# A change to a kernel

A Trainium2 kernel in raw Bass. Each change is traced through the code before it is run; then its result is given, and at the end why.

## The inputs

From the reference program:

~~~python
D_MODEL = 2048
BATCH = 1
SEQ = 256
DEPTH = 1
MEM_LEN = 256
HEAD_DIM = 128
D_MIX = D_MODEL
N_MOBA_HEADS = D_MIX // 2 // HEAD_DIM
MOBA_WIDTH = N_MOBA_HEADS * HEAD_DIM
N_MEM_HEADS = 4
MEM_WIDTH = N_MEM_HEADS * HEAD_DIM
POOL_WIDTH = D_MIX - MOBA_WIDTH - MEM_WIDTH
POOL_WINDOWS = (2, 4, 8, 16)
N_POOL_GROUPS = len(POOL_WINDOWS)
POOL_GROUP_DIM = POOL_WIDTH // N_POOL_GROUPS
MOBA_BLOCK = 256
MOBA_TOPK = 3
QUERY_CHUNK = 32
EPS = 1e-6
IN_SIZES = (MOBA_WIDTH, MOBA_WIDTH, MOBA_WIDTH, MOBA_WIDTH,
            POOL_WIDTH, POOL_WIDTH,
            MEM_WIDTH, MEM_WIDTH)
D_IN = sum(IN_SIZES)
IN_OFFSETS = [int(o) for o in np.cumsum(IN_SIZES)[:-1]]
kernel_name = "hybrid_moba_pool_memory_layer"
_drawn_inputs = setup_inputs
def setup_inputs(seed: int = 0) -> dict:
    key = jax.random.key(seed)
    ks = jax.random.split(key, 11)
    f32 = jnp.float32
    x = jax.random.normal(ks[0], (BATCH, SEQ, D_MODEL), f32)
    mem = jax.random.normal(ks[1], (BATCH, MEM_LEN, D_MODEL), f32)
    norm_g = 1.0 + 0.02 * jax.random.normal(ks[2], (DEPTH, D_MODEL), f32)
    mem_norm_g = 1.0 + 0.02 * jax.random.normal(ks[3], (DEPTH, D_MODEL), f32)
    w_in = jax.random.normal(ks[4], (DEPTH, D_MODEL, D_IN), f32) * D_MODEL ** -0.5
    w_mem_kv = jax.random.normal(ks[5], (DEPTH, D_MODEL, 2 * MEM_WIDTH), f32) * D_MODEL ** -0.5
    w_pool = jax.random.normal(ks[6], (DEPTH, N_POOL_GROUPS, POOL_GROUP_DIM, POOL_GROUP_DIM), f32) * POOL_GROUP_DIM ** -0.5
    pool_scale = 1.0 + 0.1 * jax.random.normal(ks[7], (DEPTH, POOL_WIDTH), f32)
    w_out = jax.random.normal(ks[8], (DEPTH, D_MIX, D_MODEL), f32) * D_MIX ** -0.5
    final_norm_g = 1.0 + 0.02 * jax.random.normal(ks[9], (D_MODEL,), f32)
    return {"x": x, "mem": mem, "norm_g": norm_g, "mem_norm_g": mem_norm_g,
            "w_in": w_in, "w_mem_kv": w_mem_kv, "w_pool": w_pool,
            "pool_scale": pool_scale, "w_out": w_out, "final_norm_g": final_norm_g}
def setup_inputs(seed=0):
    import zlib
    import numpy as np
    out = dict(_drawn_inputs(seed))
    spreads = {}
    factors = {'norm_g': 7.001, 'mem_norm_g': 8.0, 'final_norm_g': 2.789}
    for name, (base, spread) in spreads.items():
        noise = np.random.default_rng([zlib.crc32(name.encode()), seed]).standard_normal(out[name].shape)
        drawn = base * np.exp(spread * noise) if base else spread * noise
        out[name] = __import__('jax').numpy.asarray(drawn.astype(out[name].dtype))
    for name, factor in factors.items():
        out[name] = (out[name] * factor).astype(out[name].dtype)
    return out
~~~

## The kernel

This version passes the check below. Parts that the changes do not touch are left out, as marked.

~~~python
from contextlib import ExitStack
import concourse.bass as bass
from concourse import mybir
F32 = mybir.dt.float32
F32R = mybir.dt.float32r
ALU = mybir.AluOpType
ACT = mybir.ActivationFunctionType
AX = mybir.AxisListType
P = 128
D = 2048
S = 256
M = 256
HD = 128
KT = D // P
COLS = 512
NF = COLS // P
TH = S // P
EPS = 1e-6
SCALE = HD ** -0.5
WINDOWS = (2, 4, 8, 16)
PAD = WINDOWS[-1] // 2
MASKED = -3.0e38
WARM_UP = 12
MEM_BLOCKS = 4
TPP = 2
PPG = KT // TPP
RAW = 8
SPLIT = 4
(MK, MV, Q0, Q1, K0, K1, V0, V1, GA0, GA1, U, GP, QM, GM, OUT0) = range(15)
GROUPS = OUT0 + D // COLS
LAST = GROUPS - 1
PIECES = GROUPS * PPG
TOKENS_ON_ROWS = (MV, V0, V1)
CAUSAL_JOBS = {V1: 0, GA0: 1}
MEM_JOB = GM
JOBS = (V1, GA0, GM)
FACTOR = {Q0: SCALE, Q1: SCALE, QM: SCALE, GA0: 0.5, GA1: 0.5, GP: 0.5, GM: 0.5}
BRANCHES = (V1, GA0, GP, GM)
GATES = (GA0, GA1, GP, GM)
def build(nc, x, mem, norm_g, mem_norm_g, w_in, w_mem_kv, w_pool, pool_scale, w_out, final_g, out):
    with ExitStack() as ctx:
        def sb(name, shape, dt=F32, stack=ctx):
            return stack.enter_context(nc.sbuf_tensor(name, shape, dt))
        def sem(name):
            return ctx.enter_context(nc.semaphore(name))
        w_raw = sb("w_raw", [P, RAW, TPP, COLS])
        w_hi = sb("w_hi", [P, SPLIT, TPP, COLS], F32R)
        w_lo = sb("w_lo", [P, SPLIT, TPP, COLS], F32R)
# ... lines 49 to 53 left out
        mem_nat = sb("mem_nat", [P, TH, D], F32, early)
        x_nat = sb("x_nat", [P, TH, D], F32, early)
        early.close()
        yT = sb("yT", [P, KT, 2, S], F32R)
        early = ExitStack()
        memT = sb("memT", [P, KT, 2, S], F32R, early)
# ... lines 60 to 64 left out
        x_res = sb("x_res", [P, TH, D])
# ... lines 66 to 69 left out
        fg = sb("fg", [P, D])
# ... lines 71 to 82 left out
        squares = sb("squares", [P, D], F32, early)
        kept = ExitStack()
        diag = sb("diag", [P, TH, P], F32, kept)
        mem_rstd = sb("mem_rstd", [P, 1, M], F32, kept)
        kept.close()
        end_scaled = sb("end_scaled", [P, TH, COLS], F32, early)
# ... lines 89 to 93 left out
        ident = sb("ident", [P, P])
        mask = sb("mask", [P, P])
        ones = sb("ones", [P, P])
        rows = sb("rows", [2 * KT + NF, P])
        cols = sb("cols", [P, 2 * KT + NF])
        wp = sb("wp", [P, NF, P])
        inv_cnt = sb("inv_cnt", [P, NF, WINDOWS[-1]])
        nmax = sb("nmax", [P, NF, 2])
        sums = sb("sums", [P, NF, 2])
        rsum = sb("rsum", [P, NF, 2])
        ssq_in = sb("ssq_in", [P, 2, TH])
        ms_in = sb("ms_in", [P, 2, TH])
        rstd_in = sb("rstd_in", [P, 2, TH])
        ssq = sb("ssq", [P, TH, D // COLS])
        sst = sb("sst", [P, TH])
        ms = sb("ms", [P, TH])
        rstd = sb("rstd", [P, TH])
        power = sb("power", [P, 2])
        ps = ctx.enter_context(nc.psum_tensor("ps", [P, 8, 512], F32))
        landed = [sem(f"landed{i}") for i in range(RAW)]
        rows_landed = sem("rows_landed")
        wp_landed = sem("wp_landed")
        mem_landed = [sem(f"mem_landed{i}") for i in range(MEM_BLOCKS)]
        x_landed = [sem(f"x_landed{i}") for i in range(TH)]
        fg_landed = sem("fg_landed")
        res_landed = sem("res_landed")
        hi_done = sem("hi_done")
        lo_done = sem("lo_done")
        piece_used = sem("piece_used")
        consts_ready = sem("consts_ready")
        ones_ready = sem("ones_ready")
        pool_self = sem("pool_self")
        rows_turned = sem("rows_turned")
        cols_ready = sem("cols_ready")
        squared = sem("squared")
        ms_ready = sem("ms_ready")
        rstd_ready = sem("rstd_ready")
        table_loaded = sem("table_loaded")
        scaled = sem("scaled")
        diag_ready = sem("diag_ready")
        spread = sem("spread")
        spread_read = sem("spread_read")
# ... lines 136 to 138 left out
        turned_lo = sem("turned_lo")
# ... lines 140 to 157 left out
        summed = sem("summed")
        sq_done = sem("sq_done")
        weighted = sem("weighted")
        half_used = sem("half_used")
        ms2_ready = sem("ms2_ready")
        rstd2_ready = sem("rstd2_ready")
        finished_dve = sem("finished_dve")
        finished_act = sem("finished_act")
        stored = sem("stored")
        dve_self = sem("dve_self")
        def pieces_of(w):
            return w.rearrange("(a t p) (g c) -> g a p t c", t=TPP, p=P, c=COLS)
        kv_dram, in_dram, out_w_dram = pieces_of(w_mem_kv[0]), pieces_of(w_in[0]), pieces_of(w_out[0])
        x_dram = x[0].rearrange("(h p) d -> h p d", p=P)
        out_dram = out[0].rearrange("(h p) d -> h p d", p=P)
        def bank0(g):
            return 4 * (g % 2)
        def halves_of(n):
            if LAST * PPG <= n < LAST * PPG + SPLIT:
                return w_end[:, n % SPLIT, 0], w_end[:, n % SPLIT, 1]
            return w_hi[:, n % SPLIT], w_lo[:, n % SPLIT]
        def pieces_to_split(n):
            ahead = n - (LAST * PPG - SPLIT)
            if ahead < 0:
                return range(n + SPLIT, n + SPLIT + 1)
            return range(min(n + SPLIT + ahead, PIECES), min(n + SPLIT + ahead + 2, PIECES))
        block = ctx.enter_context(nc.Block())
        @block.sync
        def _(sp):
            for a in range(PPG):
                if a < MEM_BLOCKS:
                    c = slice(a * (D // MEM_BLOCKS), (a + 1) * (D // MEM_BLOCKS))
                    sp.dma_start(mem_nat[:, :, c], mem[0, :, c].rearrange("(h p) d -> p h d", p=P)).then_inc(mem_landed[a], 16)
                sp.dma_start(w_raw[:, a], kv_dram[0, a]).then_inc(landed[a], 16)
                if a in (5, 6):
                    sp.dma_start(x_nat[:, a - 5], x_dram[a - 5]).then_inc(x_landed[a - 5], 16)
            sp.dma_start(wp[:, :, :], w_pool[0].rearrange("g c d -> c g d")).then_inc(wp_landed, 16)
            for a in range(PPG):
                sp.wait_ge(lo_done, a + 1)
                sp.dma_start(w_raw[:, a], kv_dram[1, a]).then_inc(landed[a], 16)
            with sp.Fori(0, OUT0 - Q0) as g:
                for a in range(PPG):
                    sp.wait_ge(lo_done, g * PPG + (PPG + a + 1))
                    sp.dma_start(w_raw[:, a], in_dram[bass.ds(g, 1), a].rearrange("g p t c -> p (g t) c")
                                 ).then_inc(landed[a], 16)
            with sp.Fori(0, GROUPS - OUT0) as g:
                for a in range(PPG):
                    sp.wait_ge(lo_done, g * PPG + ((OUT0 - 1) * PPG + a + 1))
                    sp.dma_start(w_raw[:, a], out_w_dram[bass.ds(g, 1), a].rearrange("g p t c -> p (g t) c")
                                 ).then_inc(landed[a], 16)
            for h in range(TH):
                for i in range(3):
                    c = slice(i * COLS, (i + 1) * COLS)
                    sp.wait_ge(finished_dve, 3 * h + i + 1)
                    sp.dma_start(out_dram[h, :, c], x_res[:, h, c]).then_inc(stored, 16)
                sp.wait_ge(finished_act, h + 1)
                sp.dma_start(out_dram[h, :, D - COLS:], end_scaled[:, h]).then_inc(stored, 16)
            sp.wait_ge(stored, 16 * 4 * TH)
# ... lines 216 to 256 left out
        def _(pe):
            def turn_input(nat, i, kts, bank):
                for kt in kts:
                    for h in range(TH):
                        c = kt % 2 * S + h * P
                        t = pe.transpose(ps[:, bank + kt // 2 % 4, c:c + P], nat[:, h, kt * P:(kt + 1) * P], ident[:, :])
                    if kt % 2:
                        t.then_inc(turned, 1)
            def rows_are_features(n, moving):
                hi, lo = halves_of(n)
                g, a = divmod(n, PPG)
                for t in range(TPP):
                    kt = a * TPP + t
                    for f in range(NF):
                        acc = ps[:, bank0(g) + f, :]
                        pe.matmul(acc, hi[:, t, f * P:(f + 1) * P], moving[:, kt], start=(kt == 0),
                                  stop=(kt == KT - 1), skip_group_check=True)
                        m = pe.matmul(acc[:, 0:S], lo[:, t, f * P:(f + 1) * P], moving[:, kt, 0],
                                      start=False, stop=(kt == KT - 1), skip_group_check=True)
                m.then_inc(piece_used, 1)
            def rows_are_tokens(n, stationary, halves=range(TH)):
                hi, lo = halves_of(n)
                g, a = divmod(n, PPG)
                for t in range(TPP):
                    kt = a * TPP + t
                    for h in halves:
                        acc = ps[:, bank0(g) + h, :]
                        tok = slice(h * P, (h + 1) * P)
                        pe.matmul(acc, stationary[:, kt, 0, tok], hi[:, t, :], start=(kt == 0), stop=False)
                        pe.matmul(acc, stationary[:, kt, 0, tok], lo[:, t, :], start=False, stop=False)
                        m = pe.matmul(acc, stationary[:, kt, 1, tok], hi[:, t, :], start=False, stop=(kt == KT - 1))
                return m
# ... lines 289 to 328 left out
            pe.wait_ge(ones_ready, 1)
            for i in range(WARM_UP):
                pe.matmul(ps[:, 1, 0:P], ones[:, :], ones[:, :], start=True, stop=True)
            pe.wait_ge(rows_landed, 48)
            pe.wait_ge(consts_ready, 3)
            pe.transpose(ps[:, 0, 0:2 * KT + NF], rows[:, :], ident[0:2 * KT + NF, 0:2 * KT + NF]).then_inc(rows_turned, 1)
            for b in range(MEM_BLOCKS // 2):
                pe.wait_ge(mem_landed[b], 16)
                turn_input(mem_nat, 0, range(4 * b, 4 * b + 4), 4)
            for n in range(PIECES):
                g, a = divmod(n, PPG)
                if a == 0 and 2 <= g < OUT0 + 2:
                    pe.wait_ge(evacuated, g - 1)
                if a == 0 and g >= OUT0 + 2:
                    pe.wait_ge(summed, g - 1 - OUT0)
                if a == 0 and g - 1 in BRANCHES:
                    pe.wait_ge(att_ready, 2 * (BRANCHES.index(g - 1) + 1))
                if a == 0 and g == Q1:
                    pe.wait_ge(spread_read, 1)
                if a == 0 and g == Q0:
                    pe.wait_ge(turned_lo, KT)
                if g == MK:
                    pe.wait_ge(turned_lo, a + 1)
                if g == MK and a == 0:
                    pe.wait_ge(cols_ready, 1)
                if g == MV and a == 0:
                    pe.wait_ge(turned_lo, KT // 2)
                if g >= OUT0 and a % 2 == 0:
                    pe.wait_ge(y_lo, min(a // 2 + 1, len(GATES)))
                pe.wait_ge(lo_done, n + 1)
                if g == LAST:
                    m = rows_are_tokens(n, yT, range(0, 1))
                    if a == PPG - 1:
                        m.then_inc(half_used, 1)
                elif g >= OUT0:
                    rows_are_tokens(n, yT).then_inc(piece_used, 1)
                elif g in TOKENS_ON_ROWS:
                    rows_are_tokens(n, memT if g == MV else xT).then_inc(piece_used, 1)
                else:
                    rows_are_features(n, memT if g == MK else xT)
                if g == MK and a in (1, 2):
                    pe.wait_ge(mem_landed[a + 1], 16)
                    pe.wait_ge(turned_lo, 2 * a)
                    turn_input(mem_nat, 0, range(4 * a + 4, 4 * a + 8), 4)
                if g == MV and a == 1:
                    pe.wait_ge(turned_lo, KT // 2)
                    pe.wait_ge(diag_ready, 1)
                    for h in range(TH):
                        m = pe.matmul(ps[:, 7, h * P:(h + 1) * P], ones[:, :], diag[:, h], start=True, stop=True)
                    m.then_inc(spread, 1)
                if g == MV and a in (3, 5):
                    if a == 3:
                        pe.wait_ge(evacuated, MK + 1)
                        pe.wait_ge(scaled, 2)
                    else:
                        pe.wait_ge(turned_lo, KT // 2 + 4)
                    turn_input(x_nat, 1, range(4 * (a - 3), 4 * (a - 3) + 8), 0)
                if g in JOBS:
                    if a == 0:
# ... lines 388 to 400 left out
                    for i in range(NF):
                        m = pe.matmul(ps[:, bank0(g + 1) + i, 0:S], wp[:, i, :], u_pad[:, i, PAD:], start=True, stop=True)
                    m.then_inc(mixed, 1)
            for a in range(PPG):
                m = rows_are_tokens(LAST * PPG + a, yT, range(1, 2))
            m.then_inc(half_used, 1)
        @block.scalar
        def _(act):
            def split_hi(n):
                act.wait_ge(landed[n % RAW], 16 * (n // RAW + 1))
                if SPLIT <= n < LAST * PPG:
                    act.wait_ge(piece_used, n - SPLIT + 1)
                elif n == LAST * PPG:
                    act.wait_ge(piece_used, OUT0 * PPG)
                elif n >= LAST * PPG + SPLIT:
                    act.wait_ge(piece_used, n - 2 * SPLIT + 1)
                act.activation(halves_of(n)[0], w_raw[:, n % RAW], ACT.Copy).then_inc(hi_done, 1)
            def square_input(nat, i, h):
                if 2 * i + h:
                    act.wait_ge(squared, 2 * i + h)
                act.activation(squares[:, :], nat[:, h, :], ACT.Square,
                               accum_out=ssq_in[:, i, h:h + 1]).then_inc(squared, 1)
            def turned_to_hi(dst, i, b, bank):
                act.wait_ge(turned, KT // 2 * i + b + 1)
                for kt in (2 * b, 2 * b + 1):
                    gain = (KT if i == 0 else 0) + kt
                    m = act.activation(dst[:, kt, 0], ps[:, bank + b % 4, kt % 2 * S:(kt % 2 + 1) * S], ACT.Copy,
                                       scale=cols[:, gain:gain + 1])
                m.then_inc(turned_hi, 1)
            def exps(g, pair):
                j = 2 * JOBS.index(g) + pair
                act.wait_ge(max_ready, j + 1)
                for f in range(2 * pair, 2 * pair + 2):
                    for h in range(TH):
                        c, w = (h * M, M) if g == MEM_JOB else (h * P, P + h * P)
                        dst = probs_end if g == MEM_JOB else probs
                        m = act.activation(dst[:, f, c:c + w], ps[:, bank0(g + 1) + f, c:c + w], ACT.Exp,
                                           bias=nmax[:, f, h:h + 1], accum_out=sums[:, f, h:h + 1])
                m.then_inc(exp_done, 1)
# ... lines 440 to 448 left out
            def copy_att(g, pair):
                j = JOBS.index(g)
                act.wait_ge(pv_done, 2 * j + pair + 1)
                if g == MEM_JOB:
                    act.wait_ge(y_ready, 2)
                b = bank0(g + 1) + 2 * pair
                act.activation(att[:, min(j, 1), 2 * pair:2 * pair + 2], ps[:, b:b + 2, 0:S],
                               ACT.Copy).then_inc(att_ready, 1)
            act.dma_start(rows[KT:2 * KT, :], mem_norm_g.rearrange("a (r c) -> (a r) c", c=P)).then_inc(rows_landed, 16)
            act.dma_start(rows[0:KT, :], norm_g.rearrange("a (r c) -> (a r) c", c=P)).then_inc(rows_landed, 16)
            act.dma_start(rows[2 * KT:, :], pool_scale.rearrange("a (r c) -> (a r) c", c=P)).then_inc(rows_landed, 16)
            act.wait_ge(ones_ready, 1)
            act.activation(nmax[:, 0, 0:1], ones[:, 0:1], ACT.Exp).then_inc(table_loaded, 1)
            act.wait_ge(cols_ready, 1)
            for b in range(KT // 4):
                turned_to_hi(memT, 0, b, 4)
                split_hi(b)
            for n in range(PIECES):
                g, a = divmod(n, PPG)
                if a == PPG - 1 and g < OUT0 and g not in TOKENS_ON_ROWS:
# ... lines 469 to 472 left out
                        act.wait_ge(y_ready, GATES.index(g - 1) + 1)
                    act.activation(part_b[:, :, :], ps[:, bank0(g):bank0(g) + NF, S:2 * S], ACT.Copy,
                                   scale=FACTOR.get(g, 1.0)).then_inc(part_b_ready, 1)
                if g == MK and a in (1, 2):
                    turned_to_hi(memT, 0, 2 * a + 2, 4)
                    turned_to_hi(memT, 0, 2 * a + 3, 4)
                for m in pieces_to_split(n):
                    split_hi(m)
                if g == MK and a in (0, 3):
                    if a == 0:
                        for b in range(MEM_BLOCKS):
                            act.wait_ge(mem_landed[b], 16)
                    square_input(mem_nat, 0, a // 3)
                if g == MK and a in (4, 5):
                    act.wait_ge(x_landed[a - 4], 16)
                    square_input(x_nat, 1, a - 4)
                if g == MV and a in (3, 5):
                    for b in range(2 * (a - 3), 2 * (a - 3) + 4):
                        turned_to_hi(xT, 1, b, 0)
                if g in JOBS:
                    if a == 0:
# ... lines 494 to 502 left out
                if g == GA1 and a == 2:
                    act.wait_ge(scores_ready, 4)
                    for h in range(TH):
                        act.dma_start(x_res[:, h], x_dram[h]).then_inc(res_landed, 16)
                    act.dma_start(fg[:, :], final_g.rearrange("(a d) -> a d", a=1).partition_broadcast(P)
                                  ).then_inc(fg_landed, 16)
                if g == GP and a == 5:
                    act.wait_ge(mixed, 1)
                    act.wait_ge(y_ready, 1)
                    for i in range(NF):
                        m = act.activation(att[:, 0, i], ps[:, bank0(g + 1) + i, 0:S], ACT.Copy,
                                           scale=cols[:, 2 * KT + i:2 * KT + i + 1])
                        if i % 2:
                            m.then_inc(att_ready, 1)
                if g in GATES and a == PPG - 1:
                    act.wait_ge(evacuated, g + 1)
                    act.activation(part_b[:, :, :], gate[:, :, :], ACT.Tanh).then_inc(gate_tanh, 1)
                if g - 1 in GATES:
                    i = GATES.index(g - 1)
                    if a == 1:
                        act.wait_ge(y_ready, i + 1)
                        act.activation(yT[:, NF * i:NF * (i + 1), 0], gate[:, :, :], ACT.Copy).then_inc(y_hi, 1)
                if OUT0 <= g < LAST and a == PPG - 1:
                    c = (g - OUT0) * COLS
                    act.wait_ge(summed, g - OUT0 + 1)
                    for h in range(TH):
                        act.wait_ge(sq_done, TH * (g - OUT0) + h) if g > OUT0 or h else None
                        act.activation(squares[:, 0:COLS], x_res[:, h, c:c + COLS], ACT.Square,
                                       accum_out=ssq[:, h, g - OUT0:g - OUT0 + 1]).then_inc(sq_done, 1)
            for h in range(TH):
                act.wait_ge(summed, LAST - OUT0 + h + 1)
                act.wait_ge(sq_done, TH * (LAST - OUT0) + h)
                act.activation(squares[:, 0:COLS], x_res[:, h, D - COLS:], ACT.Square,
                               accum_out=ssq[:, h, LAST - OUT0:]).then_inc(sq_done, 1)
                act.wait_ge(rstd2_ready, h + 1)
                act.activation(end_scaled[:, h], end_scaled[:, h], ACT.Copy, scale=rstd[:, h:h + 1]).then_inc(finished_act, 1)
        @block.vector
        def _(dve):
            steps = [0]
            def settle(ins):
                steps[0] += 1
                ins.then_inc(dve_self, 1)
                dve.wait_ge(dve_self, steps[0])
            def split_lo(n):
                hi, lo = halves_of(n)
                dve.wait_ge(hi_done, n + 1)
                dve.tensor_tensor(lo, w_raw[:, n % RAW], hi.bitcast(F32), ALU.subtract).then_inc(lo_done, 1)
            def mean_square(i):
                dve.wait_ge(squared, 2 * i + 2)
                dve.tensor_scalar(ms_in[:, i], ssq_in[:, i], 1.0 / D, EPS, ALU.mult, ALU.add).then_inc(ms_ready, 1)
            def turned_to_lo(dst, i, b, bank):
                dve.wait_ge(turned_hi, KT // 2 * i + b + 1)
                for kt in (2 * b, 2 * b + 1):
                    gain = (KT if i == 0 else 0) + kt
                    m = dve.scalar_tensor_tensor(out=dst[:, kt, 1], in0=ps[:, bank + b % 4, kt % 2 * S:(kt % 2 + 1) * S],
                                                 scalar=cols[:, gain:gain + 1], in1=dst[:, kt, 0].bitcast(F32),
                                                 op0=ALU.mult, op1=ALU.subtract)
                m.then_inc(turned_lo, 1)
            def evacuate(g):
                if g == MV:
                    for h in range(TH):
                        m = dve.tensor_scalar(mv[:, h], ps[:, bank0(g) + h, :], rstd_in[:, 0, h:h + 1], None, ALU.mult)
                    m.then_inc(evacuated, 1)
                    return
                if g in TOKENS_ON_ROWS:
                    dst = {V0: v[:, :, 0:COLS], V1: v[:, :, COLS:]}[g]
                    dve.tensor_copy(dst, ps[:, bank0(g):bank0(g) + TH, :]).then_inc(evacuated, 1)
                    return
                dst = {MK: mkT, QM: qmT, Q0: qT[:, 0:NF], Q1: qT[:, NF:], K0: kT[:, 0:NF], K1: kT[:, NF:],
                       U: u_pad[:, :, PAD:]}.get(g, gate)
                dve.wait_ge(part_b_ready, sum(i not in TOKENS_ON_ROWS for i in range(g + 1)))
                if g in GATES and g != GA0:
                    dve.wait_ge(y_lo, GATES.index(g))
                hi_part = ps[:, bank0(g):bank0(g) + NF, 0:S]
                dve.scalar_tensor_tensor(out=dst[:, :, :], in0=hi_part, scalar=FACTOR.get(g, 1.0), in1=part_b[:, :, :],
                                         op0=ALU.mult, op1=ALU.add).then_inc(evacuated, 1)
# ... lines 579 to 621 left out
                                             ).then_inc(pooled_ready, 1)
            dve.wait_ge(table_loaded, 1)
            dve.wait_ge(rows_turned, 1)
            dve.tensor_copy(cols[:, :], ps[:, 0, 0:2 * KT + NF]).then_inc(cols_ready, 1)
            for b in range(KT // 4):
                turned_to_lo(memT, 0, b, 4)
                split_lo(b)
            for n in range(PIECES):
                g, a = divmod(n, PPG)
                if a == PPG - 1 and g < OUT0:
                    dve.wait_ge(piece_used, n + 1)
                    evacuate(g)
                if g == MK and a in (1, 2):
                    turned_to_lo(memT, 0, 2 * a + 2, 4)
                    turned_to_lo(memT, 0, 2 * a + 3, 4)
                for m in pieces_to_split(n):
                    split_lo(m)
                if g == MK and a == 4:
                    mean_square(0)
                if g == MK and a == 5:
                    dve.wait_ge(rstd_ready, 1)
                    for h in range(TH):
                        m = dve.tensor_scalar(diag[:, h], ident[:, :], rstd_in[:, 0, h:h + 1], None, ALU.mult)
                    m.then_inc(diag_ready, 1)
                if g == MK and a == 6:
                    mean_square(1)
                if g == MV and a == 1:
                    dve.wait_ge(spread, 1)
                    dve.tensor_copy(mem_rstd[:, 0, :], ps[:, 7, 0:M]).then_inc(spread_read, 1)
                if g == MV and a == 0:
                    dve.wait_ge(rstd_ready, 2)
                    for h in range(TH):
                        dve.tensor_scalar(x_nat[:, h, :], x_nat[:, h, :], rstd_in[:, 1, h:h + 1], None,
                                          ALU.mult).then_inc(scaled, 1)
                if g == MV and a in (3, 5):
                    for b in range(2 * (a - 3), 2 * (a - 3) + 4):
# ... lines 658 to 679 left out
                if OUT0 <= g < LAST and a == PPG - 1:
# ... lines 681 to 684 left out
                    dve.tensor_tensor(x_res[:, :, c:c + COLS], ps[:, bank0(g):bank0(g) + TH, :],
                                      x_res[:, :, c:c + COLS], ALU.add).then_inc(summed, 1)
            dve.wait_ge(sq_done, TH * (LAST - OUT0))
            settle(dve.tensor_reduce(sst[:, :], ssq[:, :, 0:LAST - OUT0], AX.X, ALU.add))
            settle(dve.tensor_scalar(sst[:, :], sst[:, :], 1.0 / D, EPS, ALU.mult, ALU.add))
            for h in range(TH):
                dve.wait_ge(half_used, h + 1)
                dve.tensor_tensor(x_res[:, h, D - COLS:], ps[:, bank0(LAST) + h, :], x_res[:, h, D - COLS:],
                                  ALU.add).then_inc(summed, 1)
                dve.wait_ge(summed, LAST - OUT0 + h + 1)
                dve.wait_ge(fg_landed, 16)
                dve.tensor_tensor(end_scaled[:, h], x_res[:, h, D - COLS:], fg[:, D - COLS:], ALU.mult)
                dve.wait_ge(sq_done, TH * (LAST - OUT0) + h + 1)
                dve.tensor_scalar(ms[:, h:h + 1], ssq[:, h, LAST - OUT0:], 1.0 / D, sst[:, h:h + 1], ALU.mult,
                                  ALU.add).then_inc(ms2_ready, 1)
                dve.wait_ge(rstd2_ready, h + 1)
                dve.wait_ge(weighted, TH * (LAST - OUT0))
                for c in range(0, D - COLS, COLS):
                    dve.tensor_scalar(x_res[:, h, c:c + COLS], x_res[:, h, c:c + COLS], rstd[:, h:h + 1], None,
                                      ALU.mult).then_inc(finished_dve, 1)
_INS = ["x", "mem", "norm_g", "mem_norm_g", "w_in", "w_mem_kv", "w_pool", "pool_scale", "w_out", "final_norm_g"]
def kernel(**inputs):
    import numpy as _np
    import concourse.bacc as _bacc
    from concourse import mybir as _mybir
    from concourse.bass_utils import run_bass_kernel_spmd as _run
    nc = _bacc.Bacc("TRN2", target_bir_lowering=False, num_devices=1)
    arrays, args = {}, []
    for name in _INS:
        a = _np.ascontiguousarray(inputs[name])
        arrays[f"in_{name}"] = a
        args.append(nc.dram_tensor(f"in_{name}", a.shape, _mybir.dt.from_np(a.dtype), kind="ExternalInput").ap())
    args.append(nc.dram_tensor("out_0", (1, S, D), F32, kind="ExternalOutput").ap())
    build(nc, *args)
    r = _run(nc, [arrays], core_ids=[0])
    return r.results[0]["out_0"]
~~~

## The check

Each version is built for the chip and then run in the instruction-level simulator with its race detector on. The run must end, and the outputs must be finite and agree with the reference within bounds. A version can fail by a data race, a semaphore race, a deadlock, NaN or inf, wrong values, a read of memory that it has not written, or a refusal by the build. The simulator fills memory that was never written with NaN and refuses most reads of bytes that still belong to an earlier tile.

## Change 1, to the kernel above

~~~diff
--- before.py
+++ after.py
@@ -17,13 +17,14 @@
 TH = S // P
 EPS = 1e-6
 SCALE = HD ** -0.5
+EC = COLS // 2
 WINDOWS = (2, 4, 8, 16)
 PAD = WINDOWS[-1] // 2
 MASKED = -3.0e38
 WARM_UP = 12
-MEM_BLOCKS = 4
 TPP = 2
 PPG = KT // TPP
+MC = TPP * P
 RAW = 8
 SPLIT = 4
 (MK, MV, Q0, Q1, K0, K1, V0, V1, GA0, GA1, U, GP, QM, GM, OUT0) = range(15)
@@ -94,8 +95,10 @@
         ident = sb("ident", [P, P])
         mask = sb("mask", [P, P])
         ones = sb("ones", [P, P])
-        rows = sb("rows", [2 * KT + NF, P])
-        cols = sb("cols", [P, 2 * KT + NF])
+        mem_rows = sb("mem_rows", [KT, P])
+        x_rows = sb("x_rows", [KT + NF, P])
+        mem_cols = sb("mem_cols", [P, KT])
+        x_cols = sb("x_cols", [P, KT + NF])
         wp = sb("wp", [P, NF, P])
         inv_cnt = sb("inv_cnt", [P, NF, WINDOWS[-1]])
         nmax = sb("nmax", [P, NF, 2])
@@ -104,16 +107,18 @@
         ssq_in = sb("ssq_in", [P, 2, TH])
         ms_in = sb("ms_in", [P, 2, TH])
         rstd_in = sb("rstd_in", [P, 2, TH])
-        ssq = sb("ssq", [P, TH, D // COLS])
+        ssq = sb("ssq", [P, TH, D // COLS + 1])
         sst = sb("sst", [P, TH])
         ms = sb("ms", [P, TH])
         rstd = sb("rstd", [P, TH])
         power = sb("power", [P, 2])
         ps = ctx.enter_context(nc.psum_tensor("ps", [P, 8, 512], F32))
         landed = [sem(f"landed{i}") for i in range(RAW)]
-        rows_landed = sem("rows_landed")
+        first_landed = sem("first_landed")
+        mem_rows_landed = sem("mem_rows_landed")
+        x_rows_landed = sem("x_rows_landed")
         wp_landed = sem("wp_landed")
-        mem_landed = [sem(f"mem_landed{i}") for i in range(MEM_BLOCKS)]
+        mem_landed = [sem(f"mem_landed{i}") for i in range(PPG)]
         x_landed = [sem(f"x_landed{i}") for i in range(TH)]
         fg_landed = sem("fg_landed")
         res_landed = sem("res_landed")
@@ -123,6 +128,8 @@
         consts_ready = sem("consts_ready")
         ones_ready = sem("ones_ready")
         pool_self = sem("pool_self")
+        first_hi = sem("first_hi")
+        first_lo = sem("first_lo")
         rows_turned = sem("rows_turned")
         cols_ready = sem("cols_ready")
         squared = sem("squared")
@@ -161,10 +168,13 @@
         half_used = sem("half_used")
         ms2_ready = sem("ms2_ready")
         rstd2_ready = sem("rstd2_ready")
+        end_weighted = sem("end_weighted")
         finished_dve = sem("finished_dve")
         finished_act = sem("finished_act")
         stored = sem("stored")
         dve_self = sem("dve_self")
+        ENDS = ((0, slice(D - COLS, D), LAST - OUT0), (1, slice(D - COLS, D - EC), LAST - OUT0),
+                (1, slice(D - EC, D), LAST - OUT0 + 1))
         def pieces_of(w):
             return w.rearrange("(a t p) (g c) -> g a p t c", t=TPP, p=P, c=COLS)
         kv_dram, in_dram, out_w_dram = pieces_of(w_mem_kv[0]), pieces_of(w_in[0]), pieces_of(w_out[0])
@@ -185,12 +195,15 @@
         @block.sync
         def _(sp):
             for a in range(PPG):
-                if a < MEM_BLOCKS:
-                    c = slice(a * (D // MEM_BLOCKS), (a + 1) * (D // MEM_BLOCKS))
-                    sp.dma_start(mem_nat[:, :, c], mem[0, :, c].rearrange("(h p) d -> p h d", p=P)).then_inc(mem_landed[a], 16)
-                sp.dma_start(w_raw[:, a], kv_dram[0, a]).then_inc(landed[a], 16)
-                if a in (5, 6):
-                    sp.dma_start(x_nat[:, a - 5], x_dram[a - 5]).then_inc(x_landed[a - 5], 16)
+                c = slice(a * MC, (a + 1) * MC)
+                sp.dma_start(mem_nat[:, :, c], mem[0, :, c].rearrange("(h p) d -> p h d", p=P)).then_inc(mem_landed[a], 16)
+                if a == 0:
+                    sp.dma_start(w_raw[:, 0, 0], kv_dram[0, 0, :, 0]).then_inc(first_landed, 16)
+                    sp.dma_start(w_raw[:, 0, 1], kv_dram[0, 0, :, 1]).then_inc(landed[0], 16)
+                else:
+                    sp.dma_start(w_raw[:, a], kv_dram[0, a]).then_inc(landed[a], 16)
+            for h in range(TH):
+                sp.dma_start(x_nat[:, h], x_dram[h]).then_inc(x_landed[h], 16)
             sp.dma_start(wp[:, :, :], w_pool[0].rearrange("g c d -> c g d")).then_inc(wp_landed, 16)
             for a in range(PPG):
                 sp.wait_ge(lo_done, a + 1)
@@ -267,6 +280,8 @@
                 g, a = divmod(n, PPG)
                 for t in range(TPP):
                     kt = a * TPP + t
+                    if n == 0 and t == 1:
+                        pe.wait_ge(lo_done, 1)
                     for f in range(NF):
                         acc = ps[:, bank0(g) + f, :]
                         pe.matmul(acc, hi[:, t, f * P:(f + 1) * P], moving[:, kt], start=(kt == 0),
@@ -329,12 +344,12 @@
             pe.wait_ge(ones_ready, 1)
             for i in range(WARM_UP):
                 pe.matmul(ps[:, 1, 0:P], ones[:, :], ones[:, :], start=True, stop=True)
-            pe.wait_ge(rows_landed, 48)
+            pe.wait_ge(mem_rows_landed, 16)
             pe.wait_ge(consts_ready, 3)
-            pe.transpose(ps[:, 0, 0:2 * KT + NF], rows[:, :], ident[0:2 * KT + NF, 0:2 * KT + NF]).then_inc(rows_turned, 1)
-            for b in range(MEM_BLOCKS // 2):
+            pe.transpose(ps[:, 0, 0:KT], mem_rows[:, :], ident[0:KT, 0:KT]).then_inc(rows_turned, 1)
+            for b in range(2):
                 pe.wait_ge(mem_landed[b], 16)
-                turn_input(mem_nat, 0, range(4 * b, 4 * b + 4), 4)
+                turn_input(mem_nat, 0, range(2 * b, 2 * b + 2), 4)
             for n in range(PIECES):
                 g, a = divmod(n, PPG)
                 if a == 0 and 2 <= g < OUT0 + 2:
@@ -345,17 +360,22 @@
                     pe.wait_ge(att_ready, 2 * (BRANCHES.index(g - 1) + 1))
                 if a == 0 and g == Q1:
                     pe.wait_ge(spread_read, 1)
+                    pe.wait_ge(cols_ready, 2)
                 if a == 0 and g == Q0:
                     pe.wait_ge(turned_lo, KT)
-                if g == MK:
+                if n == 0:
+                    pe.wait_ge(turned_lo, 1)
+                    pe.wait_ge(first_lo, 1)
+                if g == MK and a > 0:
                     pe.wait_ge(turned_lo, a + 1)
                 if g == MK and a == 0:
                     pe.wait_ge(cols_ready, 1)
                 if g == MV and a == 0:
-                    pe.wait_ge(turned_lo, KT // 2)
+                    pe.wait_ge(turned_lo, PPG)
                 if g >= OUT0 and a % 2 == 0:
                     pe.wait_ge(y_lo, min(a // 2 + 1, len(GATES)))
-                pe.wait_ge(lo_done, n + 1)
+                if n > 0:
+                    pe.wait_ge(lo_done, n + 1)
                 if g == LAST:
                     m = rows_are_tokens(n, yT, range(0, 1))
                     if a == PPG - 1:
@@ -366,12 +386,15 @@
                     rows_are_tokens(n, memT if g == MV else xT).then_inc(piece_used, 1)
                 else:
                     rows_are_features(n, memT if g == MK else xT)
-                if g == MK and a in (1, 2):
-                    pe.wait_ge(mem_landed[a + 1], 16)
-                    pe.wait_ge(turned_lo, 2 * a)
-                    turn_input(mem_nat, 0, range(4 * a + 4, 4 * a + 8), 4)
-                if g == MV and a == 1:
-                    pe.wait_ge(turned_lo, KT // 2)
+                if g == MK and a + 2 < PPG:
+                    pe.wait_ge(mem_landed[a + 2], 16)
+                    if a >= 2:
+                        pe.wait_ge(turned_lo, a - 1)
+                    turn_input(mem_nat, 0, range(2 * a + 4, 2 * a + 6), 4)
+                if g == MV and a == 2:
+                    pe.wait_ge(turned_lo, PPG)
+                    pe.wait_ge(x_rows_landed, 32)
+                    pe.transpose(ps[:, 7, M:M + KT + NF], x_rows[:, :], ident[0:KT + NF, 0:KT + NF])
                     pe.wait_ge(diag_ready, 1)
                     for h in range(TH):
                         m = pe.matmul(ps[:, 7, h * P:(h + 1) * P], ones[:, :], diag[:, h], start=True, stop=True)
@@ -379,9 +402,9 @@
                 if g == MV and a in (3, 5):
                     if a == 3:
                         pe.wait_ge(evacuated, MK + 1)
-                        pe.wait_ge(scaled, 2)
+                        pe.wait_ge(scaled, TH)
                     else:
-                        pe.wait_ge(turned_lo, KT // 2 + 4)
+                        pe.wait_ge(turned_lo, PPG + 4)
                     turn_input(x_nat, 1, range(4 * (a - 3), 4 * (a - 3) + 8), 0)
                 if g in JOBS:
                     if a == 0:
@@ -401,19 +424,31 @@
                     for i in range(NF):
                         m = pe.matmul(ps[:, bank0(g + 1) + i, 0:S], wp[:, i, :], u_pad[:, i, PAD:], start=True, stop=True)
                     m.then_inc(mixed, 1)
-            for a in range(PPG):
-                m = rows_are_tokens(LAST * PPG + a, yT, range(1, 2))
-            m.then_inc(half_used, 1)
+            for e in range(2):
+                for kt in range(KT):
+                    hi, lo = halves_of(LAST * PPG + kt // TPP)
+                    acc = ps[:, bank0(LAST) + 1 + e, 0:EC]
+                    c = slice(e * EC, (e + 1) * EC)
+                    pe.matmul(acc, yT[:, kt, 0, P:S], hi[:, kt % TPP, c], start=(kt == 0), stop=False)
+                    pe.matmul(acc, yT[:, kt, 0, P:S], lo[:, kt % TPP, c], start=False, stop=False)
+                    m = pe.matmul(acc, yT[:, kt, 1, P:S], hi[:, kt % TPP, c], start=False, stop=(kt == KT - 1))
+                m.then_inc(half_used, 1)
         @block.scalar
         def _(act):
             def split_hi(n):
-                act.wait_ge(landed[n % RAW], 16 * (n // RAW + 1))
                 if SPLIT <= n < LAST * PPG:
                     act.wait_ge(piece_used, n - SPLIT + 1)
                 elif n == LAST * PPG:
                     act.wait_ge(piece_used, OUT0 * PPG)
                 elif n >= LAST * PPG + SPLIT:
                     act.wait_ge(piece_used, n - 2 * SPLIT + 1)
+                if n == 0:
+                    act.wait_ge(first_landed, 16)
+                    act.activation(w_hi[:, 0, 0], w_raw[:, 0, 0], ACT.Copy).then_inc(first_hi, 1)
+                    act.wait_ge(landed[0], 16)
+                    act.activation(w_hi[:, 0, 1], w_raw[:, 0, 1], ACT.Copy).then_inc(hi_done, 1)
+                    return
+                act.wait_ge(landed[n % RAW], 16 * (n // RAW + 1))
                 act.activation(halves_of(n)[0], w_raw[:, n % RAW], ACT.Copy).then_inc(hi_done, 1)
             def square_input(nat, i, h):
                 if 2 * i + h:
@@ -422,10 +457,10 @@
                                accum_out=ssq_in[:, i, h:h + 1]).then_inc(squared, 1)
             def turned_to_hi(dst, i, b, bank):
                 act.wait_ge(turned, KT // 2 * i + b + 1)
+                gains = x_cols if i else mem_cols
                 for kt in (2 * b, 2 * b + 1):
-                    gain = (KT if i == 0 else 0) + kt
                     m = act.activation(dst[:, kt, 0], ps[:, bank + b % 4, kt % 2 * S:(kt % 2 + 1) * S], ACT.Copy,
-                                       scale=cols[:, gain:gain + 1])
+                                       scale=gains[:, kt:kt + 1])
                 m.then_inc(turned_hi, 1)
             def exps(g, pair):
                 j = 2 * JOBS.index(g) + pair
@@ -454,13 +489,20 @@
                 b = bank0(g + 1) + 2 * pair
                 act.activation(att[:, min(j, 1), 2 * pair:2 * pair + 2], ps[:, b:b + 2, 0:S],
                                ACT.Copy).then_inc(att_ready, 1)
-            act.dma_start(rows[KT:2 * KT, :], mem_norm_g.rearrange("a (r c) -> (a r) c", c=P)).then_inc(rows_landed, 16)
-            act.dma_start(rows[0:KT, :], norm_g.rearrange("a (r c) -> (a r) c", c=P)).then_inc(rows_landed, 16)
-            act.dma_start(rows[2 * KT:, :], pool_scale.rearrange("a (r c) -> (a r) c", c=P)).then_inc(rows_landed, 16)
+            def square_sum(h, c, i):
+                if sq_count[0]:
+                    act.wait_ge(sq_done, sq_count[0])
+                act.activation(squares[:, 0:c.stop - c.start], x_res[:, h, c], ACT.Square, scale=D ** -0.5,
+                               accum_out=ssq[:, h, i:i + 1]).then_inc(sq_done, 1)
+                sq_count[0] += 1
+            sq_count = [0]
+            act.dma_start(mem_rows[:, :], mem_norm_g.rearrange("a (r c) -> (a r) c", c=P)).then_inc(mem_rows_landed, 16)
             act.wait_ge(ones_ready, 1)
             act.activation(nmax[:, 0, 0:1], ones[:, 0:1], ACT.Exp).then_inc(table_loaded, 1)
+            act.dma_start(x_rows[0:KT, :], norm_g.rearrange("a (r c) -> (a r) c", c=P)).then_inc(x_rows_landed, 16)
+            act.dma_start(x_rows[KT:, :], pool_scale.rearrange("a (r c) -> (a r) c", c=P)).then_inc(x_rows_landed, 16)
             act.wait_ge(cols_ready, 1)
-            for b in range(KT // 4):
+            for b in range(SPLIT):
                 turned_to_hi(memT, 0, b, 4)
                 split_hi(b)
             for n in range(PIECES):
@@ -473,20 +515,19 @@
                         act.wait_ge(y_ready, GATES.index(g - 1) + 1)
                     act.activation(part_b[:, :, :], ps[:, bank0(g):bank0(g) + NF, S:2 * S], ACT.Copy,
                                    scale=FACTOR.get(g, 1.0)).then_inc(part_b_ready, 1)
-                if g == MK and a in (1, 2):
-                    turned_to_hi(memT, 0, 2 * a + 2, 4)
-                    turned_to_hi(memT, 0, 2 * a + 3, 4)
+                if g == MK and a + SPLIT < PPG:
+                    turned_to_hi(memT, 0, a + SPLIT, 4)
                 for m in pieces_to_split(n):
                     split_hi(m)
-                if g == MK and a in (0, 3):
-                    if a == 0:
-                        for b in range(MEM_BLOCKS):
-                            act.wait_ge(mem_landed[b], 16)
-                    square_input(mem_nat, 0, a // 3)
                 if g == MK and a in (4, 5):
-                    act.wait_ge(x_landed[a - 4], 16)
-                    square_input(x_nat, 1, a - 4)
+                    for b in range(PPG):
+                        act.wait_ge(mem_landed[b], 16)
+                    square_input(mem_nat, 0, a - 4)
+                if g == MK and a in (6, 7):
+                    act.wait_ge(x_landed[a - 6], 16)
+                    square_input(x_nat, 1, a - 6)
                 if g == MV and a in (3, 5):
+                    act.wait_ge(cols_ready, 2)
                     for b in range(2 * (a - 3), 2 * (a - 3) + 4):
                         turned_to_hi(xT, 1, b, 0)
                 if g in JOBS:
@@ -511,7 +552,7 @@
                     act.wait_ge(y_ready, 1)
                     for i in range(NF):
                         m = act.activation(att[:, 0, i], ps[:, bank0(g + 1) + i, 0:S], ACT.Copy,
-                                           scale=cols[:, 2 * KT + i:2 * KT + i + 1])
+                                           scale=x_cols[:, KT + i:KT + i + 1])
                         if i % 2:
                             m.then_inc(att_ready, 1)
                 if g in GATES and a == PPG - 1:
@@ -526,16 +567,14 @@
                     c = (g - OUT0) * COLS
                     act.wait_ge(summed, g - OUT0 + 1)
                     for h in range(TH):
-                        act.wait_ge(sq_done, TH * (g - OUT0) + h) if g > OUT0 or h else None
-                        act.activation(squares[:, 0:COLS], x_res[:, h, c:c + COLS], ACT.Square,
-                                       accum_out=ssq[:, h, g - OUT0:g - OUT0 + 1]).then_inc(sq_done, 1)
-            for h in range(TH):
-                act.wait_ge(summed, LAST - OUT0 + h + 1)
-                act.wait_ge(sq_done, TH * (LAST - OUT0) + h)
-                act.activation(squares[:, 0:COLS], x_res[:, h, D - COLS:], ACT.Square,
-                               accum_out=ssq[:, h, LAST - OUT0:]).then_inc(sq_done, 1)
-                act.wait_ge(rstd2_ready, h + 1)
-                act.activation(end_scaled[:, h], end_scaled[:, h], ACT.Copy, scale=rstd[:, h:h + 1]).then_inc(finished_act, 1)
+                        square_sum(h, slice(c, c + COLS), g - OUT0)
+            for e, (h, c, i) in enumerate(ENDS):
+                act.wait_ge(summed, LAST - OUT0 + e + 1)
+                square_sum(h, c, i)
+                if e != 1:
+                    act.wait_ge(end_weighted, h + 1)
+                    act.wait_ge(rstd2_ready, h + 1)
+                    act.activation(end_scaled[:, h], end_scaled[:, h], ACT.Copy, scale=rstd[:, h:h + 1]).then_inc(finished_act, 1)
         @block.vector
         def _(dve):
             steps = [0]
@@ -545,6 +584,14 @@
                 dve.wait_ge(dve_self, steps[0])
             def split_lo(n):
                 hi, lo = halves_of(n)
+                if n == 0:
+                    dve.wait_ge(first_hi, 1)
+                    dve.tensor_tensor(w_lo[:, 0, 0], w_raw[:, 0, 0], w_hi[:, 0, 0].bitcast(F32), ALU.subtract
+                                      ).then_inc(first_lo, 1)
+                    dve.wait_ge(hi_done, 1)
+                    dve.tensor_tensor(w_lo[:, 0, 1], w_raw[:, 0, 1], w_hi[:, 0, 1].bitcast(F32), ALU.subtract
+                                      ).then_inc(lo_done, 1)
+                    return
                 dve.wait_ge(hi_done, n + 1)
                 dve.tensor_tensor(lo, w_raw[:, n % RAW], hi.bitcast(F32), ALU.subtract).then_inc(lo_done, 1)
             def mean_square(i):
@@ -552,10 +599,10 @@
                 dve.tensor_scalar(ms_in[:, i], ssq_in[:, i], 1.0 / D, EPS, ALU.mult, ALU.add).then_inc(ms_ready, 1)
             def turned_to_lo(dst, i, b, bank):
                 dve.wait_ge(turned_hi, KT // 2 * i + b + 1)
+                gains = x_cols if i else mem_cols
                 for kt in (2 * b, 2 * b + 1):
-                    gain = (KT if i == 0 else 0) + kt
                     m = dve.scalar_tensor_tensor(out=dst[:, kt, 1], in0=ps[:, bank + b % 4, kt % 2 * S:(kt % 2 + 1) * S],
-                                                 scalar=cols[:, gain:gain + 1], in1=dst[:, kt, 0].bitcast(F32),
+                                                 scalar=gains[:, kt:kt + 1], in1=dst[:, kt, 0].bitcast(F32),
                                                  op0=ALU.mult, op1=ALU.subtract)
                 m.then_inc(turned_lo, 1)
             def evacuate(g):
@@ -622,8 +669,8 @@
                                              ).then_inc(pooled_ready, 1)
             dve.wait_ge(table_loaded, 1)
             dve.wait_ge(rows_turned, 1)
-            dve.tensor_copy(cols[:, :], ps[:, 0, 0:2 * KT + NF]).then_inc(cols_ready, 1)
-            for b in range(KT // 4):
+            dve.tensor_copy(mem_cols[:, :], ps[:, 0, 0:KT]).then_inc(cols_ready, 1)
+            for b in range(SPLIT):
                 turned_to_lo(memT, 0, b, 4)
                 split_lo(b)
             for n in range(PIECES):
@@ -631,24 +678,24 @@
                 if a == PPG - 1 and g < OUT0:
                     dve.wait_ge(piece_used, n + 1)
                     evacuate(g)
-                if g == MK and a in (1, 2):
-                    turned_to_lo(memT, 0, 2 * a + 2, 4)
-                    turned_to_lo(memT, 0, 2 * a + 3, 4)
+                if g == MK and a + SPLIT < PPG:
+                    turned_to_lo(memT, 0, a + SPLIT, 4)
                 for m in pieces_to_split(n):
                     split_lo(m)
-                if g == MK and a == 4:
+                if g == MK and a == 6:
                     mean_square(0)
-                if g == MK and a == 5:
+                if g == MK and a == 7:
                     dve.wait_ge(rstd_ready, 1)
                     for h in range(TH):
                         m = dve.tensor_scalar(diag[:, h], ident[:, :], rstd_in[:, 0, h:h + 1], None, ALU.mult)
                     m.then_inc(diag_ready, 1)
-                if g == MK and a == 6:
+                if g == MV and a == 0:
                     mean_square(1)
+                if g == MV and a == 2:
+                    dve.wait_ge(spread, 1)
+                    dve.tensor_copy(x_cols[:, :], ps[:, 7, M:M + KT + NF]).then_inc(cols_ready, 1)
+                    dve.tensor_copy(mem_rstd[:, 0, :], ps[:, 7, 0:M]).then_inc(spread_read, 1)
                 if g == MV and a == 1:
-                    dve.wait_ge(spread, 1)
-                    dve.tensor_copy(mem_rstd[:, 0, :], ps[:, 7, 0:M]).then_inc(spread_read, 1)
-                if g == MV and a == 0:
                     dve.wait_ge(rstd_ready, 2)
                     for h in range(TH):
                         dve.tensor_scalar(x_nat[:, h, :], x_nat[:, h, :], rstd_in[:, 1, h:h + 1], None,
@@ -686,21 +733,27 @@
                                       x_res[:, :, c:c + COLS], ALU.add).then_inc(summed, 1)
             dve.wait_ge(sq_done, TH * (LAST - OUT0))
             settle(dve.tensor_reduce(sst[:, :], ssq[:, :, 0:LAST - OUT0], AX.X, ALU.add))
-            settle(dve.tensor_scalar(sst[:, :], sst[:, :], 1.0 / D, EPS, ALU.mult, ALU.add))
-            for h in range(TH):
-                dve.wait_ge(half_used, h + 1)
-                dve.tensor_tensor(x_res[:, h, D - COLS:], ps[:, bank0(LAST) + h, :], x_res[:, h, D - COLS:],
+            settle(dve.tensor_scalar(sst[:, :], sst[:, :], EPS, None, ALU.add))
+            for e, (h, c, i) in enumerate(ENDS):
+                dve.wait_ge(half_used, e + 1)
+                dve.tensor_tensor(x_res[:, h, c], ps[:, bank0(LAST) + e, 0:c.stop - c.start], x_res[:, h, c],
                                   ALU.add).then_inc(summed, 1)
-                dve.wait_ge(summed, LAST - OUT0 + h + 1)
-                dve.wait_ge(fg_landed, 16)
-                dve.tensor_tensor(end_scaled[:, h], x_res[:, h, D - COLS:], fg[:, D - COLS:], ALU.mult)
-                dve.wait_ge(sq_done, TH * (LAST - OUT0) + h + 1)
-                dve.tensor_scalar(ms[:, h:h + 1], ssq[:, h, LAST - OUT0:], 1.0 / D, sst[:, h:h + 1], ALU.mult,
-                                  ALU.add).then_inc(ms2_ready, 1)
+                dve.wait_ge(summed, LAST - OUT0 + e + 1)
+                if e == 0:
+                    dve.wait_ge(fg_landed, 16)
+                weigh = dve.tensor_tensor(end_scaled[:, h, c.start - (D - COLS):c.stop - (D - COLS)], x_res[:, h, c],
+                                          fg[:, c], ALU.mult)
+                if e == 1:
+                    dve.wait_ge(sq_done, TH * (LAST - OUT0) + 2)
+                    settle(dve.tensor_tensor(sst[:, 1:2], sst[:, 1:2], ssq[:, 1, i:i + 1], ALU.add))
+                    continue
+                weigh.then_inc(end_weighted, 1)
+                dve.wait_ge(sq_done, TH * (LAST - OUT0) + e + 1)
+                dve.tensor_tensor(ms[:, h:h + 1], sst[:, h:h + 1], ssq[:, h, i:i + 1], ALU.add).then_inc(ms2_ready, 1)
                 dve.wait_ge(rstd2_ready, h + 1)
                 dve.wait_ge(weighted, TH * (LAST - OUT0))
-                for c in range(0, D - COLS, COLS):
-                    dve.tensor_scalar(x_res[:, h, c:c + COLS], x_res[:, h, c:c + COLS], rstd[:, h:h + 1], None,
+                for b in range(0, D - COLS, COLS):
+                    dve.tensor_scalar(x_res[:, h, b:b + COLS], x_res[:, h, b:b + COLS], rstd[:, h:h + 1], None,
                                       ALU.mult).then_inc(finished_dve, 1)
 _INS = ["x", "mem", "norm_g", "mem_norm_g", "w_in", "w_mem_kv", "w_pool", "pool_scale", "w_out", "final_norm_g"]
 def kernel(**inputs):
~~~

### Trace

1. The diff in order.
 - Constants: `EC` = 256 and `MC` = 256; `MEM_BLOCKS` goes.
 - Buffers: `rows`/`cols` become `mem_rows`, `x_rows`, `mem_cols`, `x_cols`; `ssq` gets a fifth column.
 - Semaphores: `first_landed`, two rows semaphores, eight `mem_landed`, `first_hi`, `first_lo`, `end_weighted`.
 - `ENDS` holds three end parts.
 - SP: memory arrives in eight column blocks, piece 0 in two halves, `x_nat` last.
 - PE: shorter row transpose, turns one block at a time, `x_rows` transposed into bank 7, last half split over banks 1 and 2.
 - ACT/DVE: piece 0 by halves, turns one per piece, squares moved to pieces 4-7, new tail.

2. Piece 0. SP fills `w_raw[:, 0, 0]` with `first_landed` and `w_raw[:, 0, 1]` with `landed[0]`. ACT waits 16 on each before reading that half. DVE waits `first_hi` 1 and `hi_done` 1, then gives `first_lo` 1 and `lo_done` 1. PE waits `first_lo` 1 before t=0 and `lo_done` 1 before t=1. Can SP refill slot 0 under a reader? It waits `lo_done` 1, which comes after both DVE reads in DVE's strict FIFO, and these follow both ACT reads. Piece 8 then waits `landed[0]` 32, the second increment of 16. The counts agree.

3. Memory turns. Before the loop PE turns b=0,1 into banks 4,5. After a=0..5 it turns b=a+2 into bank 4+(a+2)%4. At a=2, b=4 reuses bank 4 behind `turned_lo` 1; at a=5, b=7 reuses bank 7 behind `turned_lo` 4, so b=3 has been read. Columns 256a..256a+255 hold kt 2a and 2a+1, matching `mem_landed[a + 2]` for kt 2a+4 and 2a+5.

4. Does this ring stall? The ACT prelude does b=0,1 with pieces 0,1, then b=2 needs `turned` 3, given after PE piece 0, which needs only `turned_lo` 1 and `lo_done` 1. b=3 follows PE piece 1. ACT at n=0 needs `turned` 5, after PE piece 2, covered by prelude values 3 and 3. ACT at n=3 needs `turned` 8, after PE piece 5, needing `turned_lo` 6 and `lo_done` 6, supplied by DVE n=1. ACT's `split_hi(7)` needs `piece_used` 4. No cycle.

5. Statistics. ACT squares memory at n=4,5 after all eight blocks, and x at n=6,7. DVE waits `squared` 2 at n=6, `rstd_ready` 1 at n=7, `squared` 4 at n=8, `rstd_ready` 2 at n=9. At n=7 DVE evacuates MK before `diag`; that needs `part_b_ready` 1, which ACT issues before its last square. ACT n=7 waits for PE's eight MK pieces, which need nothing later. The x scaling is after the x squares through the statistics chain.

6. Does moving `squares` collide with an aliased tensor? It is allocated on `early`, and lines 71 to 82 and 89 to 93 are left out. The x square at n=7 can now run beside DVE's write of `mkT` at n=7. The printed lines show no overlap of those addresses, so no fault follows from them. It stays a residual uncertainty.

7. Bank 7 in MV. MV tokens use banks 4 and 5. At a=2 PE waits `turned_lo` 8, so ACT and DVE have finished b=7, then `x_rows_landed` 32 for two 16-count DMAs, so neither can be missing. The transpose takes 20 rows and a 20x20 identity and writes columns 256..275. The two `diag` matmuls write columns 0..255; does start=True damage the transpose? The Trainium skill's PSUM page says it clears bits over the bank and leaves data, and nothing accumulates there. `spread` follows the last matmul, and matmuls complete in program order. DVE reads both parts in `x_cols` and `mem_rstd` copies. PE's next bank 7 use is Q1, behind `spread_read` 1 and `cols_ready` 2.

8. Readers of the columns. `mem_cols` is written from bank 0 columns 0..15 before `cols_ready` 1; ACT waits on it, and DVE reads after `turned_hi`. MK's writes to bank 0 wait on it too. For x, ACT waits `cols_ready` 2 at n=11; DVE's later read waits `turned_hi` 9, which follows that wait. `x_cols[:, KT + i]` reads the pool scale stored in `x_rows[KT:]`. PE at n=11 waits `scaled` 2 and `evacuated` 1 before banks 0-3, and the second batch waits `turned_lo` 12. DVE at n=10 needs `spread`, and PE piece 10 already has its splits from n=6. No stall there.

9. Last projection. LAST = 18, base bank 0. The first half goes to bank 0; e=0 uses bank 1, e=1 bank 2, 256 columns each, starting at kt=0. Group 16's reads of banks 0,1 are covered by `summed` 3. Bank 2 was last used by branch work before OUT0, covered by `att_ready` 8. Pieces 144..147 sit in `w_end`, 148..151 in `w_hi`/`w_lo`; all eight `lo_done` waits precede this loop. `half_used` becomes 1, 2, 3, so DVE reads each bank only after PE has left it.

10. Tail values. Earlier groups leave `sq_done` 6 and `summed` 3. The parts raise `summed` to 4, 5, 6 and `sq_done` to 7, 8, 9; every wait matches. Is the mean still right? `Square` with scale D**-0.5 gives x²/D, `sst` sums columns 0..2 and adds EPS once. Row half 0 adds column 3. Row half 1 adds column 3 through `settle`, then column 4. This is the complete mean square. Each square waits for the preceding one through `sq_count`.

11. Tail ordering. At e=1 the weighing writes `end_scaled[:, 1, 0:256]` with no increment; does ACT read it too early? ACT scales only at e=2 behind `end_weighted` 2, from the later DVE write of columns 256..511. ACT at e=0 waits `end_weighted` 1 and `rstd2_ready` 1. DVE supplies `ms2_ready` 1 without waiting for e=1, so there is no ring. `finished_act` reaches 2 and `finished_dve` 6, as SP expects.

12. Legality and space. Operands are fp32 or float32r, in SBUF or PSUM, on engines that may read them, and DMAs touch no PSUM. The growth is about 520 bytes a partition, and the full space total cannot be formed. Nine more semaphores are added.

13. The riskiest new access is the shared use of bank 7 with `x_cols`, closed by `spread` and then by `cols_ready` 2. The moved `squares` write is the one place resting on unprinted allocations. No printed line gives a fault, so a pass is the forecast.

Verdict before the run: it passes the check (chance of passing: 82 in 100).

### Result

The version passed the check.

## Why change 1 passed

A near version failed with a data race:

~~~text
PsumBankConflict: PSUM bank conflict (core 0): DVE READ(ps) and the earlier PE WRITE(ps) both use PSUM bank 7, partitions 0-31, and nothing orders them: the earlier instruction is PE instruction #212 and engine DVE is only synchronized with PE instructions through #210.
Prior Instruction I-575 :  PE Matmult out=[dt.float32@ps_set+3712:[[4096, 128], [1, 128]]] in=[dt.float32@diag_set+128:[[256, 128], [1, 128]], dt.float32@ones_set:[[128, 128], [1, 128]]] start_tensor_calc=True stop_tensor_calc=True tile_size=(128, 128) tile_position=(0, 0)  update:S[spread]++1
[cut]
~~~

From that version to this one:

~~~diff
--- before.py
+++ after.py
@@ -395,5 +395,5 @@
                     pe.wait_ge(turned_lo, PPG)
                     pe.wait_ge(x_rows_landed, 32)
-                    pe.transpose(ps[:, 7, M:M + KT + NF], x_rows[:, :], ident[0:KT + NF, 0:KT + NF]).then_inc(rows_turned, 1)
+                    pe.transpose(ps[:, 7, M:M + KT + NF], x_rows[:, :], ident[0:KT + NF, 0:KT + NF])
                     pe.wait_ge(diag_ready, 1)
                     for h in range(TH):
@@ -693,7 +693,6 @@
                     mean_square(1)
                 if g == MV and a == 2:
-                    dve.wait_ge(rows_turned, 2)
+                    dve.wait_ge(spread, 1)
                     dve.tensor_copy(x_cols[:, :], ps[:, 7, M:M + KT + NF]).then_inc(cols_ready, 1)
-                    dve.wait_ge(spread, 1)
                     dve.tensor_copy(mem_rstd[:, 0, :], ps[:, 7, 0:M]).then_inc(spread_read, 1)
                 if g == MV and a == 1:
~~~

The place most easily broken is PSUM bank 7 during MV. At a=2 PE writes the `x_rows` transpose into columns 256..275 of that bank, then two `diag` matmuls into columns 0..255. DVE reads both ranges. The columns are disjoint, but the bank is one, and the Trainium skill's PSUM page says a DVE read beside a PE write in one bank and quadrant collides whatever the address, so the guard must be per bank.

In the passing version `dve.wait_ge(spread, 1)` stands before the `x_cols` copy. `spread` is incremented by the last `diag` matmul, and matmuls complete in program order, so all three PE writes are over before either DVE read.

The near version let the `x_cols` copy start after `dve.wait_ge(rows_turned, 2)`, signalled by the transpose alone, with the `spread` wait only after that copy. That orders the copy's own data, but not the `diag` matmuls that follow on PE. The message says this: DVE was synchronized with PE only through #210, while the prior write, I-575, is PE #212, reading `diag_set+128`, the h=1 matmul that updates `spread`. The DVE read is the `x_cols` copy, since the other copy waits for `spread` in both versions.

On a chip. No chip run of this version is shown, and a pass in the simulator leaves that open.

The trace in hindsight. The forecast was right. Step 7 decided it: it placed the transpose and both `diag` matmuls in bank 7, and noted that `spread` follows the last matmul before both DVE copies. It asked about has-written bits rather than a bank collision, though the `spread` wait it names covers the collision as well.

Step 9 is false in its numbers. OUT0 is 14 and GROUPS is 18, so LAST is 17 and its base bank is 4: the first half goes to bank 4, and e=0 and e=1 use banks 5 and 6, not 1 and 2 as steps 1 and 9 say. At g=17 the wait is `summed` 2, which covers group 15's reads of banks 4 and 5. Bank 6 was last written by group GM, and `evacuated` 14, awaited at g=15, covers its read; `att_ready` 8 is not what guards it. The last pieces are 136..139 in `w_end` and 140..143 in `w_hi`/`w_lo`. The conclusion that the banks are free still holds.

Step 6 rested on left-out allocations; the pass settles that doubt for the simulator only.

To carry over. When a change puts a second PE result into a PSUM bank and quadrant that another engine reads, check that the reader's wait covers every PE write there that does not itself wait for that read, not merely the write of the columns it reads.
